# A change to a kernel

A Trainium2 kernel in Tile. Each change is traced through the code before it is run; then its result is given, and at the end why.

## The inputs

From the reference program:

~~~python
D_MODEL = 1024
BATCH = 1
SEQ = 512
DEPTH = 2
N_HEADS = 8
N_KV_HEADS = 2
HEAD_DIM = 64
ATTN_WIDTH = N_HEADS * HEAD_DIM
KV_WIDTH = N_KV_HEADS * HEAD_DIM
WINDOW = 128
BLOCK = 128
ROPE_DIM = HEAD_DIM // 4
ROPE_THETA = 500000.0
CONV_WIDTH = D_MODEL - ATTN_WIDTH
CONV_K = 3
MIX_WIDTH = ATTN_WIDTH + CONV_WIDTH
IN_WIDTH = ATTN_WIDTH + 2 * KV_WIDTH + 3 * CONV_WIDTH
SPLITS = (ATTN_WIDTH, ATTN_WIDTH + KV_WIDTH, ATTN_WIDTH + 2 * KV_WIDTH,
          ATTN_WIDTH + 2 * KV_WIDTH + CONV_WIDTH, ATTN_WIDTH + 2 * KV_WIDTH + 2 * CONV_WIDTH)
N_EXPERT_GROUPS = 4
EXPERTS_PER_GROUP = 8
N_EXPERTS = N_EXPERT_GROUPS * EXPERTS_PER_GROUP
TOP_K = 2
D_EXPERT = 512
MOE_BLOCK = 256
EPS = 1e-6
NEG_INF = -1e30
kernel_name = "hymba_style_hybrid_encoder"
_drawn_inputs = setup_inputs
def setup_inputs(seed: int = 0) -> dict:
    key = jax.random.key(seed)
    ks = jax.random.split(key, 17)
    f32 = jnp.float32
    nrm = lambda k, shape, scale: jax.random.normal(k, shape, f32) * scale
    res_scale = (2.0 * DEPTH) ** -0.5
    return {
        "x": nrm(ks[0], (BATCH, SEQ, D_MODEL), 1.0),
        "norm_mix": 1.0 + nrm(ks[1], (DEPTH, D_MODEL), 0.02),
        "w_in": nrm(ks[2], (DEPTH, D_MODEL, IN_WIDTH), D_MODEL ** -0.5),
        "attn_sink": nrm(ks[3], (DEPTH, N_HEADS), 0.5),
        "conv_w": nrm(ks[4], (DEPTH, CONV_K, CONV_WIDTH), CONV_K ** -0.5),
        "norm_attn_out": 1.0 + nrm(ks[5], (DEPTH, ATTN_WIDTH), 0.02),
        "norm_conv_out": 1.0 + nrm(ks[6], (DEPTH, CONV_WIDTH), 0.02),
        "w_out": nrm(ks[7], (DEPTH, MIX_WIDTH, D_MODEL), MIX_WIDTH ** -0.5 * res_scale),
        "norm_ffn": 1.0 + nrm(ks[8], (DEPTH, D_MODEL), 0.02),
        "w_router_group": nrm(ks[9], (DEPTH, D_MODEL, N_EXPERT_GROUPS), D_MODEL ** -0.5),
        "b_router_group": nrm(ks[10], (DEPTH, N_EXPERT_GROUPS), 0.01),
        "w_router_expert": nrm(ks[11], (DEPTH, D_MODEL, N_EXPERTS), D_MODEL ** -0.5),
        "b_router_expert": nrm(ks[12], (DEPTH, N_EXPERTS), 0.01),
        "w_expert_gate": nrm(ks[13], (DEPTH, N_EXPERTS, D_MODEL, D_EXPERT), D_MODEL ** -0.5),
        "w_expert_up": nrm(ks[14], (DEPTH, N_EXPERTS, D_MODEL, D_EXPERT), D_MODEL ** -0.5),
        "w_expert_down": nrm(ks[15], (DEPTH, N_EXPERTS, D_EXPERT, D_MODEL), D_EXPERT ** -0.5 * res_scale),
        "norm_final": 1.0 + nrm(ks[16], (D_MODEL,), 0.02),
    }
def setup_inputs(seed=0):
    import zlib
    import numpy as np
    out = dict(_drawn_inputs(seed))
    spreads = {}
    factors = {'attn_sink': 8.0,
     'norm_attn_out': 3.4,
     'norm_conv_out': 3.776,
     'norm_ffn': 2.805,
     'b_router_group': 5.68,
     'b_router_expert': 5.755,
     'norm_final': 2.864}
    for name, (base, spread) in spreads.items():
        noise = np.random.default_rng([zlib.crc32(name.encode()), seed]).standard_normal(out[name].shape)
        drawn = base * np.exp(spread * noise) if base else spread * noise
        out[name] = __import__('jax').numpy.asarray(drawn.astype(out[name].dtype))
    for name, factor in factors.items():
        out[name] = (out[name] * factor).astype(out[name].dtype)
    return out
~~~

## The kernel

This version passes the check below.

~~~python
from contextlib import ExitStack
import numpy as np
import concourse.bass as bass
import concourse.tile as tile
from concourse import mybir
from concourse._compat import with_exitstack
F32 = mybir.dt.float32
F32R = mybir.dt.float32r
BF16 = mybir.dt.bfloat16
I32 = mybir.dt.int32
AF = mybir.ActivationFunctionType
OP = mybir.AluOpType
AX = mybir.AxisListType
P = 128
D = 1024
S = 512
NT = S // P
ND = D // P
DEPTH = 2
H = 8
HD = 64
E = 32
G = 4
EG = 8
DE = 512
NEG = -1e30
EPS = 1e-6
ROPE = 16
HALF = 8
FAR = 65536.0
STATIC = 3
BLOCKS = [
    [(0, 64), (1, 64)],
    [(2, 64), (19, 32), (20, 32)],
    [(7, 64), (8, 64)],
    [(21, 32), (22, 32), (23, 32), (24, 32)],
    [(9, 64), (10, 64)],
    [(3, 128)],
    [(4, 96), (25, 32)],
    [(11, 64), (12, 64)],
    [(5, 96), (26, 32)],
    [(13, 64), (14, 64)],
    [(6, 96), (27, 32)],
    [(15, 64), (16, 64)],
    [(28, 32), (29, 32), (30, 32), (31, 32)],
    [(17, 64), (18, 64)],
]
NBLK = len(BLOCKS)
GROUPS = [[0]] + [[b, b + 1] for b in range(1, NBLK - 1, 2)] + [[NBLK - 1]]
GROUP_OF = [g for g, bs in enumerate(GROUPS) for _ in bs]
RANK, BASE, SLOTS, OFF, FIRST = [], [], [], [], []
for _b, _blk in enumerate(BLOCKS):
    FIRST.append(len(RANK))
    _o = 0
    for _r, _c in _blk:
        RANK.append(_r)
        BASE.append(_b * P + _o)
        SLOTS.append(_c)
        OFF.append(_o)
        _o += _c
    assert _o == P
assert sorted(RANK) == list(range(E)) and min(SLOTS) == 32 and RANK[:STATIC] == list(range(STATIC))
MAXB = 32
def tiles_of(off, n):
    out = []
    while n:
        w = 128 if n >= 128 else 64 if n >= 64 else 32
        out.append((off, w))
        off, n = off + w, n - w
    return out
_cols = {}
_n = 0
for _name, _w in (("id", P), ("tri", P), ("iota", S), ("tok", NT), ("base", 1), ("slots", 1), ("order", 1), ("below", E + 1),
                  ("force", E), ("first", E), ("rev", G), ("rank", 4)):
    _cols[_name] = (_n, _n + _w)
    _n += _w
C_N = _n
M_N = 2 * S + 3 * P + P
def shape_constants():
    c = np.zeros((P, C_N), np.float32)
    def put(name, v):
        a, b = _cols[name]
        c[:len(v), a:b] = v
    ones = np.ones((P, 1), np.float32)
    put("id", np.eye(P))
    put("tri", np.arange(P)[:, None] < np.arange(P)[None, :])
    put("iota", ones * np.arange(S)[None, :])
    put("tok", np.arange(P)[:, None] + P * np.arange(NT)[None, :] + 1)
    for name, v in (("base", BASE), ("slots", SLOTS), ("order", np.arange(E))):
        put(name, np.array(v)[:, None])
    put("below", np.arange(E)[:, None] < np.arange(E + 1)[None, :])
    force = (E - 1 - np.arange(E)).astype(np.float32)
    force[:STATIC] = 2.0 ** (21 - np.arange(STATIC))
    put("force", ones * force[None, :])
    put("first", np.eye(E)[:1].T * np.ones((1, E)))
    put("rev", ones * (G - np.arange(G))[None, :])
    a, _ = _cols["rank"]
    c[:E, a] = RANK
    c[:E, a + 1] = force
    c[:E, a + 2] = SLOTS
    m = np.zeros((P, M_N), np.float32)
    pos = np.arange(S, dtype=np.float32)
    inv = np.float32(500000.0) ** (-np.arange(0, ROPE, 2, dtype=np.float32) / np.float32(ROPE))
    ang = pos[:, None] * inv[None, :].astype(np.float32)
    cos, sin = np.cos(ang).astype(np.float32), np.sin(ang).astype(np.float32)
    m[:, :S] = 1.0
    for b in (0, HD):
        for d in range(HALF):
            m[b + d, 2 * S + 3 * P + b + d + HALF] = 1.0
            m[b + d + HALF, 2 * S + 3 * P + b + d] = -1.0
            for r in (b + d, b + d + HALF):
                m[r, :S] = cos[:, d]
                m[r, S:2 * S] = sin[:, d]
    qi, kj = np.arange(P)[:, None], np.arange(3 * P)[None, :]
    m[:, 2 * S:2 * S + 3 * P] = np.where(np.abs(kj - P - qi) <= P, 0.0, NEG)
    return np.concatenate([c, m], axis=1)
HEAD = "c0 c1 n0 c2 n1 t0 c3 n2 t1 n3 t2 w0 t3 w1"
R_ATT, R_CNV, R_W, R_F, R_L = 0, 4, 8, 20, 28
N4 = 34
N2 = 6
KEEP_MIX, KEEP_OUT, KEEP_ROUTE, KEEP_FIRST, KEEP_MOE = 19, 17, 4, 4, 8
class Engine:
    def __init__(self, tc, engine):
        self.tc, self.engine, self.pinned = tc, engine, False
    def __getattr__(self, name):
        fn = getattr(self.engine, name)
        return (lambda *args, **kw: self.tc.keep_in_program_order(fn(*args, **kw))) if self.pinned else fn
@with_exitstack
def trunk(ctx, tc, x_d, norm_mix, w_in, attn_sink, conv_w, norm_attn_out, norm_conv_out, w_out,
          norm_ffn, w_rg, b_rg, w_re, b_re, w_gate, w_up, w_down, norm_final, consts, out, overflow=True):
    nc = tc.nc
    V, A, T, GP = (Engine(tc, e) for e in (nc.vector, nc.scalar, nc.tensor, nc.gpsimd))
    ctx.enter_context(tc.manual_schedule(engines={mybir.EngineType.SP}))
    fix = ctx.enter_context(tc.tile_pool(name="fix", bufs=1))
    t4p = ctx.enter_context(tc.tile_pool(name="t4", bufs=N4))
    t2p = ctx.enter_context(tc.tile_pool(name="t2", bufs=N2))
    smp = ctx.enter_context(tc.tile_pool(name="sm", bufs=1))
    psp = ctx.enter_context(tc.tile_pool(name="ps", bufs=2, space=bass.MemoryType.PSUM))
    def t4(shape, dt=F32):
        return t4p.tile(list(shape), dt, name="t4", tag="t4")
    def t2(shape, dt=F32):
        return t2p.tile(list(shape), dt, name="t2", tag="t2")
    def ps(tag, shape=(P, 512)):
        return psp.tile(list(shape), F32, name=tag, tag=tag, bufs=1 if tag in "DF" else 2)
    def small(name, shape, dt=F32, bufs=1):
        return smp.tile(list(shape), dt, name=name, tag=name, bufs=bufs)
    def f(ap):
        return ap.bitcast(F32)
    todo = []
    live = {}
    mem = {"held": 0, "keep": KEEP_MIX, "routed": -1}
    expert_of = {}
    def rows(w, n):
        return w.rearrange("(k p) c -> p k c", p=P)
    def load(key, shape, src, gate=-1):
        todo.append((key, shape, src, gate))
    FT = [("k", 4), ("v", 5), (("q", 0), 0)]
    for c in range(4):
        FT += [(("u", c), 14 + c), (("c", c), 10 + c), (("b", c), 6 + c)]
        if c < 3:
            FT.append((("q", c + 1), c + 1))
    for l in range(DEPTH):
        load(("gm", l), (P, D), norm_mix[l][None, :].broadcast_to([P, D]))
        for n, (_, c) in enumerate(FT):
            load(("in", l, n), (P, ND, P), rows(w_in[l][:, c * P:(c + 1) * P], ND))
            if n == 0:
                load(("rope", l), (P, 2, S), consts[:, C_N:C_N + 2 * S].rearrange("p (a b) -> p a b", a=2))
                load(("mask", l), (P, 4 * P), consts[:, C_N + 2 * S:C_N + M_N])
        for kh in (1, 0):
            for n in range(2):
                for kk in range(2):
                    k0 = kh * 512 + kk * 256
                    load(("out", l, kh, n, kk), (P, 2, 512), rows(w_out[l][k0:k0 + 256, n * 512:(n + 1) * 512], 2))
        load(("gf", l), (P, D), norm_ffn[l][None, :].broadcast_to([P, D]))
        for blk in range(NBLK):
            os = range(FIRST[blk], FIRST[blk] + len(BLOCKS[blk]))
            part = [(kq, nm, w, o) for kq in range(4) for nm, w in (("g", w_gate), ("u", w_up)) for o in os]
            if blk:
                part.sort(key=lambda p: p[3] >= STATIC)
            for kq, nm, w, o in part:
                load((nm, l, o, kq), (P, 2, DE), (w, l, o, kq * 256, kq * 256 + 256), l if o >= STATIC else -1)
            for kq in range(4):
                for o in os:
                    load(("d", l, o, kq), (P, D), (w_down, l, o, kq * P, kq * P + P), l if o >= STATIC else -1)
    load(("gz",), (P, D), norm_final[None, :].broadcast_to([P, D]))
    todo.reverse()
    def expert(l, o):
        if (l, o) not in expert_of:
            expert_of[l, o] = nc.values_load(
                perm[l][o:o + 1, 0:1], engines=[mybir.EngineType.SP], min_val=0, max_val=E - 1,
                skip_runtime_bounds_check_because="a permutation of the experts' numbers")
        return expert_of[l, o]
    perm = {}
    def pump(most=10 ** 6):
        while most and todo and mem["held"] < N4 - mem["keep"] and todo[-1][3] <= mem["routed"]:
            key, shape, src, _ = todo.pop()
            if isinstance(src, tuple):
                w, l, o, k0, k1 = src
                if o < STATIC:
                    src = w[l, o][k0:k1]
                else:
                    src = w[l][bass.ds(expert(l, o), 1), k0:k1, :].rearrange("o p f -> (o p) f")
                if len(shape) == 3:
                    src = rows(src, shape[1])
            t = t4(shape)
            nc.sync.dma_start(t, src)
            live[key] = t
            mem["held"] += 1
            most -= 1
    def keep(n):
        mem["keep"] = n
        pump()
    def done(key):
        del live[key]
        mem["held"] -= 1
        pump()
    x = fix.tile([P, NT, D], F32, name="x")
    cst = fix.tile([P, C_N], F32, name="cst")
    npar = DEPTH * R_L
    par = t2([npar, P])
    sink = fix.tile([P, DEPTH, H], F32, name="sink")
    rb = fix.tile([P, DEPTH, G + E], F32, name="rb")
    wr = fix.tile([P, DEPTH, ND, G + E], F32, name="wr")
    def load_x(t):
        nc.sync.dma_start(x[:, t], x_d[0, t * P:(t + 1) * P, :])
    load_x(0)
    pump(1)
    nc.sync.dma_start(cst[:, :P], consts[:, :P])
    for t in range(1, NT):
        load_x(t)
    pump(6)
    nc.sync.dma_start(cst[:, P:], consts[:, P:C_N])
    for l in range(DEPTH):
        b = l * R_L
        for src, o, n in ((norm_attn_out, R_ATT, 4), (norm_conv_out, R_CNV, 4), (norm_ffn, R_F, ND)):
            nc.sync.dma_start(par[b + o:b + o + n, :], src[l].rearrange("(r p) -> r p", p=P))
        nc.sync.dma_start(par[b + R_W:b + R_W + 12, :], conv_w[l].rearrange("t (r p) -> (t r) p", p=P))
    nc.sync.dma_start(sink, attn_sink[None].broadcast_to([P, DEPTH, H]))
    pump(6)
    nc.sync.dma_start(rb[:, :, :G], b_rg[None].broadcast_to([P, DEPTH, G]))
    nc.sync.dma_start(rb[:, :, G:], b_re[None].broadcast_to([P, DEPTH, E]))
    for l in range(DEPTH):
        nc.sync.dma_start(wr[:, l, :, :G], w_rg[l].rearrange("(k p) e -> p k e", p=P))
        nc.sync.dma_start(wr[:, l, :, G:], w_re[l].rearrange("(k p) e -> p k e", p=P))
    pump()
    def C(name):
        a, b = _cols[name]
        return cst[:, a:b]
    ident, iota = C("id"), C("iota")
    onesf = fix.tile([P, 2], F32, name="onesf")
    V.memset(onesf, 1.0)
    onesb = fix.tile([P, P], BF16, name="onesb")
    V.memset(onesb, 1.0)
    manyb = fix.tile([P, E], BF16, name="manyb")
    V.memset(manyb, float(E))
    mhalf = fix.tile([P, 8], F32, name="mhalf")
    V.memset(mhalf, -0.5)
    trib = fix.tile([P, P], BF16, name="trib")
    prm = fix.tile([P, npar], F32, name="prm")
    def pin(*engines):
        for e in (V, A, T, GP):
            e.pinned = e in engines
    def late_parameters():
        pin(V, T)
        V.tensor_copy(trib, C("tri"))
        pp = ps("F", (P, P))
        T.transpose(pp[:, :npar], par, ident[:npar, :npar])
        V.tensor_copy(prm, pp[:, :npar])
        pin()
    def router_weights():
        for l in range(DEPTH):
            pin(V)
            V.tensor_tensor(wr[:, l], wr[:, l], prm[:, l * R_L + R_F:l * R_L + R_F + ND, None].to_broadcast([P, ND, G + E]),
                            op=OP.mult)
            pin()
    def transpose4(dst, srcs):
        for n, s in enumerate(srcs):
            T.transpose(dst[:, n * P:(n + 1) * P], s, ident)
    def rstd_of(ss, n, width):
        o = small("rstd", [P, 4], bufs=8)
        GP.tensor_scalar(o[:, :n], ss, 1.0 / width, EPS, op0=OP.mult, op1=OP.add)
        GP.tensor_tensor(o[:, :n], o[:, :n], mhalf[:, :n], op=OP.pow)
        return o
    def row_rstd(t):
        ss = small("ss", [P, 1], bufs=4)
        junk = t2([P, D], BF16)
        A.activation(junk, x[:, t], AF.Square, accum_out=ss)
        return rstd_of(ss, 1, D)
    def split(src, scale, hi, lo):
        if scale is None:
            A.activation(hi, src, AF.Copy)
            V.tensor_sub(lo, src, f(hi))
        else:
            A.activation(hi, src, AF.Copy, scale=scale)
            V.scalar_tensor_tensor(lo, src, scale, f(hi), op0=OP.mult, op1=OP.subtract)
    def halves(shape):
        return [[fix.tile(shape, F32R, name=f"{m}{n}", tag=f"{m}{n}") for n in range(2)] for m in ("hi", "lo")]
    wsp = {}
    def wsplit(l, n):
        hi, lo = t4([P, ND, P], F32R), t4([P, ND, P], F32R)
        split(live["in", l, n], None, hi, lo)
        wsp[n] = (hi, lo)
        done(("in", l, n))
    def mixer(l, before):
        b0 = l * R_L
        g_att, g_cnv = prm[:, b0 + R_ATT:b0 + R_ATT + 4], prm[:, b0 + R_CNV:b0 + R_CNV + 4]
        cw = prm[:, b0 + R_W:b0 + R_W + 12].rearrange("p (t c) -> p t c", t=3)
        hhi, hlo = halves([P, 4, S])
        pin(V, A, T)
        rs, hs = {}, {}
        def stage(what, t):
            if what == "c":
                before(t)
                rs[t] = row_rstd(t)
            elif what == "n":
                hs[t] = t4([P, D])
                V.scalar_tensor_tensor(hs[t], x[:, t], rs[t][:, 0:1], live["gm", l], op0=OP.mult, op1=OP.mult)
            elif what == "w":
                wsplit(l, t)
            else:
                h = hs.pop(t)
                for kh in range(2):
                    p = ps("B")
                    transpose4(p, [h[:, (kh * 4 + k) * P:(kh * 4 + k + 1) * P] for k in range(4)])
                    s = (slice(None), slice(None), slice(t * P, (t + 1) * P))
                    split(p.rearrange("p (k t) -> p k t", k=4), None, hhi[kh][s], hlo[kh][s])
        for what in HEAD.split():
            stage(what[0], int(what[1]))
        done(("gm", l))
        pin()
        rope, mask = live["rope", l], live["mask", l]
        cos, sin, rot = rope[:, 0], rope[:, 1], mask[:, 3 * P:4 * P]
        st, q, vt = {}, {}, t2([P, NT, P])
        kzt = [t4([P, 2, S]) for _ in range(2)]
        kz = {(g, hf): kzt[g][:, hf] for g in range(2) for hf in range(2)}
        qt = {}
        yc = [t4([P, 2, S]) for _ in range(2)]
        ya = [t4([P, 2, S]) for _ in range(2)]
        SM, PT, Y = {}, {}, {}
        def proj(n, p, k0, k1):
            hi, lo = wsp[n]
            for k in range(k0, k1):
                a, b = hhi[k // 4][:, k % 4], hlo[k // 4][:, k % 4]
                T.matmul(p, hi[:, k], a, start=k == 0, stop=False)
                T.matmul(p, hi[:, k], b, start=False, stop=False)
                T.matmul(p, lo[:, k], a, start=False, stop=k == ND - 1)
        def roped(p, scale):
            a, b = t2([P, S]), t2([P, S])
            A.activation(a, p, AF.Copy, scale=scale)
            w = ps("A")
            T.matmul(w, rot, a, start=True, stop=True)
            GP.tensor_mul(a, a, cos)
            V.tensor_mul(b, w, sin)
            return a, b
        def take(what, p):
            if what == "k":
                a, b = roped(p, 1.0)
                V.tensor_add(a, a, b)
                for g in range(2):
                    for hf in range(2):
                        z = kz[g, hf]
                        GP.memset(z[(1 - hf) * HD:(2 - hf) * HD], 0.0)
                        GP.tensor_copy(z[hf * HD:(hf + 1) * HD], a[g * HD:(g + 1) * HD])
            elif what == "v":
                a = t2([P, S])
                A.activation(a, p, AF.Copy)
                w = ps("A", (P, S))
                transpose4(w, [a[:, t * P:(t + 1) * P] for t in range(NT)])
                A.activation(vt, w.rearrange("p (t c) -> p t c", t=NT), AF.Copy)
            elif what[0] == "q":
                a, b = roped(p, HD ** -0.5)
                j = what[1]
                if j % 2 == 0:
                    qt[j // 2] = t4([P, 2, S])
                q[j] = qt[j // 2][:, j % 2]
                V.tensor_add(q[j], a, b)
            elif what[0] == "u":
                st["u"] = t2([P, S])
                A.activation(st["u"], p, AF.Copy)
            elif what[0] == "c":
                cu = t4([P, S + 2])
                GP.memset(cu[:, 0:1], 0.0)
                GP.memset(cu[:, S + 1:S + 2], 0.0)
                c, v = what[1], st["u"]
                V.tensor_mul(cu[:, 1:S + 1], p, v)
                A.activation(v, cu[:, 1:S + 1], AF.Copy, scale=cw[:, 1, c:c + 1])
                V.scalar_tensor_tensor(v, cu[:, 0:S], cw[:, 0, c:c + 1], v, op0=OP.mult, op1=OP.add)
                V.scalar_tensor_tensor(v, cu[:, 2:S + 2], cw[:, 2, c:c + 1], v, op0=OP.mult, op1=OP.add)
            else:
                c = what[1]
                V.tensor_mul(yc[c // 2][:, c % 2], p, st["u"])
                sums("c", c, yc[c // 2][:, c % 2])
        ssp = ps("F", (P, 2, NT))
        def sums(half, c, y):
            sq = t2([P, S])
            A.activation(sq, y, AF.Square)
            n = 0 if half == "c" else 1
            for t in range(NT):
                T.matmul(ssp[:, n, t:t + 1], sq[:, t * P:(t + 1) * P], onesf[:, 0:1], start=n == 0 and c == 0 and t == 0,
                         stop=c == 3, skip_group_check=True)
        def half_rstd(n):
            s = small("hs", [P, NT], bufs=2)
            V.tensor_copy(s, ssp[:, n])
            return rstd_of(s, NT, 512)
        def span(i):
            return max(i - 1, 0), min(i + 1, NT - 1)
        def scores(u):
            j, i = u
            k0, k1 = span(i)
            w, m0 = (k1 - k0 + 1) * P, (k0 - i + 1) * P
            nb = small("nb", [P, 4, 2], bufs=3)
            sm = t4([P, 2, 3 * P])
            for hf in range(2):
                h = 2 * j + hf
                s = ps("C")
                T.matmul(s[:, :w], q[j][:, i * P:(i + 1) * P], kz[j // 2, hf][:, k0 * P:(k1 + 1) * P],
                         start=True, stop=True)
                V.tensor_tensor_reduce(sm[:, hf, :w], s[:, :w], mask[:, m0:m0 + w], 1.0,
                                       sink[:, l, h:h + 1], OP.add, OP.max, nb[:, 0, hf:hf + 1])
            V.tensor_scalar(nb[:, 1], nb[:, 0], -1.0, None, op0=OP.mult)
            V.tensor_add(nb[:, 3], sink[:, l, 2 * j:2 * j + 2], nb[:, 1])
            for hf in range(2):
                A.activation(sm[:, hf, :w], sm[:, hf, :w], AF.Exp, bias=nb[:, 1, hf:hf + 1],
                             accum_out=nb[:, 2, hf:hf + 1])
            A.activation(nb[:, 3], nb[:, 3], AF.Exp)
            SM[u] = (sm, nb)
        def normalise(u):
            k0, k1 = span(u[1])
            w = (k1 - k0 + 1) * P
            sm, nb = SM[u]
            V.tensor_add(nb[:, 2], nb[:, 2], nb[:, 3])
            V.reciprocal(nb[:, 2], nb[:, 2])
            for hf in range(2):
                V.tensor_scalar(sm[:, hf, :w], sm[:, hf, :w], nb[:, 2, hf:hf + 1], None, op0=OP.mult)
        def turn(u):
            k0, k1 = span(u[1])
            n = k1 - k0 + 1
            sm, _ = SM.pop(u)
            pt = t4([P, 2, 3 * P])
            for hf in range(2):
                w = ps("B")
                transpose4(w, [sm[:, hf, b * P:(b + 1) * P] for b in range(n)])
                A.activation(pt[:, hf, :n * P], w[:, :n * P], AF.Copy)
            PT[u] = pt
        def values(u):
            j, i = u
            k0, k1 = span(i)
            pt = PT.pop(u)
            if i == 0:
                Y[j] = ps("D")
            g = j // 2
            for b in range(k1 - k0 + 1):
                for hf in range(2):
                    T.matmul(Y[j][hf * HD:(hf + 1) * HD, i * P:(i + 1) * P], vt[:, k0 + b, g * HD:(g + 1) * HD],
                             pt[:, hf, b * P:(b + 1) * P], start=b == 0, stop=b == k1 - k0)
            if i == NT - 1:
                V.tensor_copy(ya[j // 2][:, j % 2], Y[j])
                sums("a", j, ya[j // 2][:, j % 2])
                del Y[j], q[j]
        units = {}
        for j in range(4):
            for i in range(NT):
                units[4 + 4 * j + i] = (j, i)
        def step(n, body):
            a, b = units.get(n), units.get(n - 1)
            if a:
                scores(a)
            body[0]()
            if a:
                normalise(a)
            if b:
                turn(b)
            body[1]()
            if b:
                values(b)
        nf = len(FT)
        for n in range(nf):
            p = ps("A")
            def first():
                proj(n, p, 0, 4)
                if n + 2 < nf:
                    if n < 2:
                        pin(V, A)
                    wsplit(l, n + 2)
                    pin()
                if l == 0 and n == 2:
                    late_parameters()
                if l == 0 and n == 10:
                    router_weights()
            def second():
                proj(n, p, 4, ND)
                take(FT[n][0], p)
                del wsp[n]
            step(n, (first, second))
        done(("rope", l))
        keep(KEEP_OUT)
        yhi, ylo = halves([P, 4, S])
        for c in range(4):
            split(yc[c // 2][:, c % 2], g_cnv[:, c:c + 1], yhi[1][:, c], ylo[1][:, c])
        rc = half_rstd(0)
        wo = {}
        def osplit(kh, n, kk):
            hi, lo = t4([P, 2, S], F32R), t4([P, 2, S], F32R)
            split(live["out", l, kh, n, kk], None, hi, lo)
            wo[kh, n, kk] = (hi, lo)
            done(("out", l, kh, n, kk))
        def out_group(kh, n, t, rr):
            p = ps("A")
            s = slice(t * P, (t + 1) * P)
            for k in range(4):
                hi, lo = wo[kh, n, k // 2]
                T.matmul(p, yhi[kh][:, k, s], hi[:, k % 2], start=k == 0, stop=False)
                T.matmul(p, yhi[kh][:, k, s], lo[:, k % 2], start=False, stop=False)
                T.matmul(p, ylo[kh][:, k, s], hi[:, k % 2], start=False, stop=k == 3)
            xs = x[:, t, n * 512:(n + 1) * 512]
            V.scalar_tensor_tensor(xs, p, rr[:, t:t + 1], xs, op0=OP.mult, op1=OP.add)
        groups = [(1, n, t) for n in range(2) for t in range(NT)]
        for kk in range(2):
            osplit(1, 0, kk)
        n = nf
        while groups:
            a, b = groups.pop(0), groups.pop(0)
            if a[1:] == (0, 2):
                for kk in range(2):
                    osplit(1, 1, kk)
            step(n, (lambda: out_group(*a, rc), lambda: out_group(*b, rc)))
            n += 1
        done(("mask", l))
        for c in range(4):
            split(ya[c // 2][:, c % 2], g_att[:, c:c + 1], yhi[0][:, c], ylo[0][:, c])
        ra = half_rstd(1)
        for n in range(2):
            for kk in range(2):
                osplit(0, n, kk)
        tok = router(l)
        for t in range(NT):
            out_group(0, 0, t, ra)
            if t == NT - 1:
                tok.logits(t, 0)
            if t:
                tok(t - 1)
            out_group(0, 1, t, ra)
        keep(KEEP_ROUTE)
        tok(NT - 1)
        return tok.st
    def router(l):
        gf = live["gf", l]
        hx = {}
        L = small("L", [P, NT, G + E])
        v = small("rv", [P, 24, NT])
        w32 = t4([P, 6, NT, E])
        me, oh1, oh2, wk, ge, rks = (w32[:, n] for n in range(6))
        ab = small("ab", [P, NT, E], BF16)
        m8 = small("m8", [P, NT, 8])
        i8 = small("i8", [P, NT, 8], mybir.dt.uint32)
        rev, io32 = C("rev"), iota[:, :E]
        lg = {}
        def logits(t, kh):
            if kh == 0:
                lg[t] = ps("C", (P, G + E))
            p = ps("B")
            transpose4(p, [x[:, t, (kh * 4 + k) * P:(kh * 4 + k + 1) * P] for k in range(4)])
            xt = t2([P, 4, P])
            A.activation(xt, p.rearrange("p (k t) -> p k t", k=4), AF.Copy)
            for k in range(4):
                T.matmul(lg[t], xt[:, k], wr[:, l, kh * 4 + k], start=kh == 0 and k == 0, stop=kh == 1 and k == 3)
        def tok(t):
            rs = row_rstd(t)
            for kh in range(2):
                if t < NT - 1 or kh:
                    logits(t, kh)
            V.scalar_tensor_tensor(L[:, t], lg.pop(t), rs[:, 0:1], rb[:, l], op0=OP.mult, op1=OP.add)
            w = small("w4", [P, 3, G], bufs=2)
            V.tensor_reduce(v[:, 0, t:t + 1], L[:, t, :G], axis=AX.X, op=OP.max)
            V.scalar_tensor_tensor(w[:, 0], L[:, t, :G], v[:, 0, t:t + 1], rev, op0=OP.is_ge, op1=OP.mult)
            V.tensor_reduce(v[:, 3, t:t + 1], w[:, 0], axis=AX.X, op=OP.max)
            V.tensor_scalar(w[:, 1], rev, v[:, 3, t:t + 1], 1.0, op0=OP.is_equal, op1=OP.subtract)
            V.scalar_tensor_tensor(me[:, t].rearrange("p (g e) -> p g e", g=G), w[:, 1, :, None].to_broadcast([P, G, EG]),
                                   -NEG, L[:, t, G:].rearrange("p (g e) -> p g e", g=G), op0=OP.mult, op1=OP.add)
            V.max(m8[:, t], me[:, t])
            V.max_index(i8[:, t], m8[:, t], me[:, t])
            V.tensor_scalar(oh1[:, t], io32, i8[:, t, 0:1], None, op0=OP.is_equal)
            V.scalar_tensor_tensor(ab[:, t], io32, i8[:, t, 1:2], oh1[:, t], op0=OP.is_equal, op1=OP.add)
            V.tensor_scalar(oh2[:, t], io32, i8[:, t, 1:2], None, op0=OP.is_equal)
            h = t4([P, D])
            if t % 2 == 0:
                n = 1 - t // 2
                hx[t // 2] = [fix.tile([P, 2, D], F32R, name=f"{m}{n}", tag=f"{m}{n}") for m in ("hi", "lo")]
            hi, lo = (m[:, t % 2] for m in hx[t // 2])
            if t < NT - 1:
                V.scalar_tensor_tensor(h, x[:, t], rs[:, 0:1], gf, op0=OP.mult, op1=OP.mult)
                A.activation(hi, h, AF.Copy)
                (GP if t < 2 else V).tensor_sub(lo, h, f(hi))
                return
            cut = [slice(n * 512, (n + 1) * 512) for n in range(2)]
            for s in cut:
                A.activation(h[:, s], x[:, t, s], AF.Copy, scale=rs[:, 0:1])
                GP.tensor_mul(h[:, s], h[:, s], gf[:, s])
            for s in cut:
                A.activation(hi[:, s], h[:, s], AF.Copy)
                GP.tensor_sub(lo[:, s], h[:, s], f(hi[:, s]))
            done(("gf", l))
        tok.logits = logits
        tok.st = dict(hx=hx, L=L, v=v, oh1=oh1, oh2=oh2, wk=wk, me=me, ge=ge, rks=rks, ab=ab, m8=m8)
        return tok
    def route(l, q, first):
        ab, v, rks, ge, sv = q["ab"], q["v"], q["rks"], q["ge"], q["me"]
        a0 = _cols["rank"][0]
        kc, kr = ps("A", (P, 4)), ps("A", (P, E))
        T.matmul(kc[:E, 0:1], ident[:E, :E], cst[:E, a0 + 1:a0 + 2], start=True, stop=False)
        T.matmul(kr[:E], C("first")[:E], C("force")[:E], start=True, stop=False)
        for t in range(NT):
            T.matmul(kc[:E, 0:1], ab[:, t], manyb[:, 0:1], start=False, stop=t == NT - 1)
        for t in range(NT):
            T.matmul(kr[:E], manyb, ab[:, t], start=False, stop=t == NT - 1)
        rk = ps("D", (P, NT, E))
        n0 = len(BLOCKS[0])
        far = small("far", [P, NT, n0])
        oh = t4([P, NT, P], F32R)
        for t in range(NT):
            for u in range(t):
                T.matmul(rk[:, t], onesb, ab[:, u], start=u == 0, stop=False)
            T.matmul(rk[:, t], trib, ab[:, t], start=t == 0, stop=True)
            V.scalar_tensor_tensor(far[:, t], ab[:, t, :n0], -FAR, rk[:, t, :n0], op0=OP.mult, op1=OP.add)
            for e in range(n0):
                V.tensor_scalar(oh[:, t, OFF[e]:OFF[e] + SLOTS[e]], iota[:, :SLOTS[e]], far[:, t, e:e + 1], FAR,
                                op0=OP.subtract, op1=OP.is_equal)
        q["oh"] = oh
        rest = first()
        sc = small("sc", [E, 8])
        V.tensor_copy(sc[:, 0:1], kc[:E, 0:1])
        above = small("above", [E, E], BF16)
        V.tensor_scalar(above, kr[:E], sc[:, 0:1], None, op0=OP.is_lt)
        rp = ps("B", (P, E))
        T.matmul(rp, onesb[:E], above, start=True, stop=True)
        mt = small("mt", [E, E])
        V.tensor_scalar(mt, rp[:E], cst[:E, a0:a0 + 1], None, op0=OP.is_equal)
        pf = small("pf", [E, E])
        V.tensor_tensor(pf, mt, iota[:E, :E], op=OP.mult)
        V.tensor_reduce(sc[:, 1:2], pf, axis=AX.X, op=OP.add)
        pm = small("perm", [E, 1], I32, bufs=2)
        V.tensor_copy(pm, sc[:, 1:2])
        perm[l] = pm
        rest()
        V.tensor_copy(rks, rk)
        bp = ps("A", (P, 3, E))
        for n, name in enumerate(("slots", "base", "order")):
            T.matmul(bp[:, n], C(name)[:E].to_broadcast([E, P]), mt, start=True, stop=True)
        bc = [bp[:, n, None, :].to_broadcast([P, NT, E]) for n in range(3)]
        V.tensor_tensor(ge, rks, bc[0], op=OP.is_ge)
        V.scalar_tensor_tensor(sv, ge, FAR, rks, op0=OP.mult, op1=OP.add)
        V.tensor_tensor(sv, sv, bc[1], op=OP.add)
        for t in range(NT):
            for n, oh in ((0, q["oh1"]), (1, q["oh2"])):
                V.tensor_tensor_reduce(q["wk"][:, t], sv[:, t], oh[:, t], 1.0, 0.0, OP.mult, OP.add, v[:, 16 + n, t:t + 1])
        rows_b = small("rowsb", [P, 2, E])
        V.tensor_copy(rows_b[:, 0], bp[:, 0])
        V.tensor_copy(rows_b[:, 1], bp[:, 2])
        q.update(sc=sc, mt=mt, rows=rows_b)
    def gates(q):
        v, wk, m8 = q["v"], q["wk"], q["m8"]
        def col(n):
            return v[:, n, :]
        w = small("g4", [P, NT, G])
        V.tensor_tensor(w, q["L"][:, :, :G], v[:, 0, :, None].to_broadcast([P, NT, G]), op=OP.subtract)
        A.activation(w, w, AF.Exp)
        V.tensor_tensor(col(8), m8[:, :, 1], m8[:, :, 0], op=OP.subtract)
        A.activation(col(8), col(8), AF.Exp)
        V.tensor_reduce(col(1), w, axis=AX.X, op=OP.add)
        V.reciprocal(col(2), col(1))
        V.tensor_scalar(col(9), col(8), 1.0, None, op0=OP.add)
        V.reciprocal(col(9), col(9))
        V.tensor_tensor(col(10), col(2), col(9), op=OP.mult)
        V.tensor_tensor(col(11), col(10), col(8), op=OP.mult)
        gt = small("gt", [P, NT, E])
        io32 = iota[:, None, :E].to_broadcast([P, NT, E])
        ob = q["rows"][:, 1, None, :].to_broadcast([P, NT, E])
        for n, oh in ((0, q["oh1"]), (1, q["oh2"])):
            V.tensor_tensor(wk, oh, ob, op=OP.mult)
            V.tensor_reduce(col(18 + n), wk, axis=AX.X, op=OP.add)
            V.tensor_tensor(wk, io32, v[:, 18 + n, :, None].to_broadcast([P, NT, E]), op=OP.is_equal)
            V.tensor_tensor(gt if n == 0 else wk, wk, v[:, 10 + n, :, None].to_broadcast([P, NT, E]), op=OP.mult)
        V.tensor_add(gt, gt, wk)
        sq = small("sq", [P, len(GROUPS) - 1, 2, NT])
        for g in range(1, len(GROUPS)):
            GP.tensor_scalar(sq[:, g - 1], v[:, 16:18, :], -float(GROUPS[g][0] * P), None, op0=OP.add)
        return gt, sq
    def past(q):
        v, oh1, oh2, wk, ab = (q[n] for n in ("v", "oh1", "oh2", "wk", "ab"))
        def col(n):
            return v[:, n, :]
        sc = q["sc"]
        cn = ps("B", (P, 4))
        a0 = _cols["rank"][0]
        for t in range(NT):
            T.matmul(cn[:E, 0:1], ab[:, t], onesb[:, 0:1], start=t == 0, stop=t == NT - 1)
        T.matmul(cn[:E, 1:2], q["mt"], cst[:E, a0 + 2:a0 + 3], start=True, stop=True)
        V.tensor_copy(sc[:, 3:4], cn[:E, 1:2])
        V.tensor_tensor(sc[:, 2:3], cn[:E, 0:1], sc[:, 3:4], op=OP.subtract)
        V.tensor_scalar(sc[:, 5:6], sc[:, 2:3], 0.0, None, op0=OP.is_gt)
        for b in range(1, 4):
            V.tensor_scalar(sc[:, 6:7], sc[:, 2:3], float(P * b), None, op0=OP.is_gt)
            V.tensor_tensor(sc[:, 5:6], sc[:, 5:6], sc[:, 6:7], op=OP.add)
        nbb = t2([E, P])
        V.tensor_copy(nbb, sc[:, 5:6].to_broadcast([E, P]))
        bp = ps("B", (P, E + 1))
        T.matmul(bp, nbb, C("below")[:E], start=True, stop=True)
        bs = small("bs", [P, E + 1])
        V.tensor_copy(bs, bp)
        rb_ = small("rowso", [P, E])
        V.scalar_tensor_tensor(rb_, bs[:, :E], float(P), q["rows"][:, 0], op0=OP.mult, op1=OP.subtract)
        V.tensor_scalar(rb_, rb_, 1.0, None, op0=OP.add)
        ov = q["me"]
        V.tensor_tensor(ov, q["rks"], rb_[:, None, :].to_broadcast([P, NT, E]), op=OP.add)
        V.tensor_tensor(ov, ov, q["ge"], op=OP.mult)
        for n, oh in ((0, oh1), (1, oh2)):
            V.tensor_tensor(wk, oh, ov, op=OP.mult)
            V.tensor_reduce(col(20 + n), wk, axis=AX.X, op=OP.add)
            V.tensor_scalar(col(20 + n), col(20 + n), -1.0, None, op0=OP.add)
        eb = t4([1, MAXB, E])
        V.tensor_tensor(eb, bs[0:1, None, 1:E + 1].to_broadcast([1, MAXB, E]),
                        iota[0:1, :MAXB, None].to_broadcast([1, MAXB, E]), op=OP.is_le)
        et = small("et", [1, MAXB])
        V.tensor_reduce(et, eb, axis=AX.X, op=OP.add)
        V.tensor_scalar(et, et, float(E - 1), None, op0=OP.min)
        ni = small("ni", [1, 4], I32)
        V.tensor_copy(ni[:, 0:1], bs[0:1, E:E + 1])
        return et, ni
    def spill(l, q, et, ni):
        hx, v = q["hx"], q["v"]
        def col(n):
            return v[:, n, :]
        jc = small("jc", [P, 1])
        V.memset(jc, 0.0)
        nblk = nc.values_load(ni[0:1, 0:1], min_val=0, max_val=MAXB,
                              skip_runtime_bounds_check_because="an expert's slots are 32 at least: fewer blocks than experts")
        wbuf = [t4([P, D]) for _ in range(4)]
        with tc.If(nblk > 0), tc.For_i(0, nblk, 1):
            e1 = small("e1", [1, MAXB])
            V.tensor_scalar(e1, iota[0:1, :MAXB], jc[0:1, 0:1], None, op0=OP.is_equal)
            V.tensor_tensor(e1, e1, et, op=OP.mult)
            ef = small("ef", [1, 1])
            V.tensor_reduce(ef, e1, axis=AX.X, op=OP.add)
            ei = small("ei", [1, 1], I32)
            V.tensor_copy(ei, ef)
            ev = nc.values_load(ei[0:1, 0:1], engines=[mybir.EngineType.SP], min_val=0, max_val=E - 1,
                                skip_runtime_bounds_check_because="an expert's number, at most 31")
            sl = small("sl", [P, 2, NT])
            js = small("js", [P, 1])
            V.tensor_scalar(js, jc, float(P), None, op0=OP.mult)
            for n in range(2):
                V.tensor_scalar(sl[:, n], col(20 + n), js, None, op0=OP.subtract)
            oh = t2([P, NT, P], F32R)
            og = t2([P, NT, P])
            wk1 = t2([P, NT, P])
            for t in range(NT):
                V.tensor_scalar(oh[:, t], iota[:, :P], sl[:, 0, t:t + 1], None, op0=OP.is_equal)
                V.tensor_scalar(wk1[:, t], iota[:, :P], sl[:, 1, t:t + 1], None, op0=OP.is_equal)
                V.tensor_scalar(og[:, t], f(oh[:, t]), v[:, 10, t:t + 1], None, op0=OP.mult)
                V.scalar_tensor_tensor(og[:, t], wk1[:, t], v[:, 11, t:t + 1], og[:, t], op0=OP.mult, op1=OP.add)
                V.tensor_tensor(oh[:, t], f(oh[:, t]), wk1[:, t], op=OP.add)
            hg = t4([P, ND, P])
            for c in range(ND):
                p = ps("B")
                for t in range(NT):
                    for n, hp in enumerate(hx[t // 2]):
                        T.matmul(p[:, :P], hp[:, t % 2, c * P:(c + 1) * P], oh[:, t],
                                 start=t == 0 and n == 0, stop=t == NT - 1 and n == 1)
                V.tensor_copy(hg[:, c], p[:, :P])
            pg, pu = ps("A"), ps("A")
            for k in range(ND):
                w = wbuf[k % 4].rearrange("p (a b) -> p a b", a=2)
                for n, src in ((0, w_gate), (1, w_up)):
                    nc.sync.dma_start(w[:, n], src[l][bass.ds(ev, 1), k * P:(k + 1) * P, :].rearrange("o p f -> (o p) f"))
                T.matmul(pg, hg[:, k], w[:, 0], start=k == 0, stop=k == ND - 1)
                T.matmul(pu, hg[:, k], w[:, 1], start=k == 0, stop=k == ND - 1)
            a = wk1.rearrange("p t s -> p (t s)")
            A.activation(a, pg, AF.Silu)
            V.tensor_mul(a, a, pu)
            p = ps("B")
            transpose4(p, [a[:, c * P:(c + 1) * P] for c in range(4)])
            at = t2([P, 4, P])
            V.tensor_copy(at, p.rearrange("p (c t) -> p c t", c=4))
            py = [ps("C"), ps("C")]
            for c in range(4):
                w = wbuf[c]
                nc.sync.dma_start(w, w_down[l][bass.ds(ev, 1), c * P:(c + 1) * P, :].rearrange("o p f -> (o p) f"))
                for n in range(2):
                    T.matmul(py[n], at[:, c], w[:, n * 512:(n + 1) * 512], start=c == 0, stop=c == 3)
            y = t4([P, D])
            for n in range(2):
                V.tensor_copy(y[:, n * 512:(n + 1) * 512], py[n])
            for t in range(NT):
                p = ps("B")
                T.transpose(p[:, :P], og[:, t], ident)
                ot = wk1[:, t]
                V.tensor_copy(ot, p[:, :P])
                for n in range(2):
                    pc = ps("C")
                    T.matmul(pc, ot, y[:, n * 512:(n + 1) * 512], start=True, stop=True)
                    xs = x[:, t, n * 512:(n + 1) * 512]
                    V.tensor_add(xs, xs, pc)
            V.tensor_scalar(jc, jc, 1.0, None, op0=OP.add)
    def moe(l, before):
        hg, tg, yy, ohq = {}, {}, {}, {}
        st = {}
        def onehot(g, s):
            oh = t4([P, NT, len(GROUPS[g]) * P], F32R)
            for t in range(NT):
                io = iota[:, :oh.shape[2]]
                V.tensor_scalar(oh[:, t], io, s(0, t), None, op0=OP.is_equal)
                V.scalar_tensor_tensor(oh[:, t], io, s(1, t), f(oh[:, t]), op0=OP.is_equal, op1=OP.add)
            ohq[g] = oh
        def gather_one(g):
            b, = GROUPS[g]
            oh, hs = ohq[g], t4([P, D])
            hg[b] = t4([P, ND, P])
            pn = [ps("F"), ps("C")]
            for t in range(NT):
                for n in range(2):
                    for m, hp in enumerate(st["hx"][t // 2]):
                        T.matmul(pn[n], oh[:, t], hp[:, t % 2, n * 512:(n + 1) * 512],
                                 start=t == 0 and m == 0, stop=t == NT - 1 and m == 1)
            def rest():
                for n in range(4):
                    s = slice(n * 256, (n + 1) * 256)
                    A.activation(hs[:, s], pn[n // 2][:, n % 2 * 256:(n % 2 + 1) * 256], AF.Copy)
                    p = ps("B", (P, 2, P))
                    for c in range(2):
                        T.transpose(p[:, c], hs[:, (2 * n + c) * P:(2 * n + c + 1) * P], ident)
                    A.activation(hg[b][:, 2 * n:2 * n + 2], p, AF.Copy)
            return rest
        def gather(g, c0, c1):
            bs = GROUPS[g]
            if c0 == 0:
                for b in bs:
                    hg[b] = t4([P, ND, P])
            oh = ohq[g]
            for c in range(c0, c1, 2):
                p = ps("B", (P, 2, 256))
                for cc in range(2):
                    for t in range(NT):
                        for m, hp in enumerate(st["hx"][t // 2]):
                            T.matmul(p[:, cc], hp[:, t % 2, (c + cc) * P:(c + cc + 1) * P], oh[:, t],
                                     start=t == 0 and m == 0, stop=t == NT - 1 and m == 1)
                for j, b in enumerate(bs):
                    A.activation(hg[b][:, c:c + 2, :], p[:, :, j * P:(j + 1) * P], AF.Copy)
        def slots(g):
            oh = ohq.pop(g)
            for j, b in enumerate(GROUPS[g]):
                m, o0 = len(BLOCKS[b]), FIRST[b]
                p = ps("B", (P, 8))
                for t in range(NT):
                    T.matmul(p[:, 0:1], f(oh[:, t, j * P:(j + 1) * P]), C("tok")[:, t:t + 1], start=t == 0, stop=t == NT - 1)
                for t in range(NT):
                    T.matmul(p[:, 1:1 + m], f(oh[:, t, j * P:(j + 1) * P]), st["gt"][:, t, o0:o0 + m],
                             start=t == 0, stop=t == NT - 1)
                a = small("tg", [P, 2], bufs=4)
                V.tensor_scalar(a[:, 0:1], p[:, 0:1], -1.0, None, op0=OP.add)
                for i in range(m):
                    for s, w in tiles_of(OFF[o0 + i], SLOTS[o0 + i]):
                        V.tensor_copy(a[s:s + w, 1:2], p[s:s + w, 1 + i:2 + i])
                tg[b] = a
        def block(b, between):
            os = range(FIRST[b], FIRST[b] + len(BLOCKS[b]))
            pieces = [(o, s, w) for o in os for s, w in tiles_of(OFF[o], SLOTS[o])]
            pg, pu = ps("A"), ps("A")
            for kq in range(4):
                for nm, p in (("g", pg), ("u", pu)):
                    for k in range(2):
                        for o, s, w in pieces:
                            T.matmul(p[s:s + w], hg[b][:, kq * 2 + k, s:s + w], live[nm, l, o, kq][:, k],
                                     start=kq == 0 and k == 0, stop=kq == 3 and k == 1)
                    for o in os:
                        done((nm, l, o, kq))
                between.get(kq, lambda: None)()
            del hg[b]
            a = t2([P, DE])
            A.activation(a, pg, AF.Silu)
            V.tensor_mul(a, a, pu)
            between.get("a", lambda: None)()
            p = ps("B")
            transpose4(p, [a[:, c * P:(c + 1) * P] for c in range(4)])
            at = t2([P, 4, P])
            A.activation(at, p.rearrange("p (c t) -> p c t", c=4), AF.Copy)
            between.get("y", lambda: None)()
            py = [ps("C"), ps("C")]
            for c in range(4):
                for n in range(2):
                    for o, s, w in pieces:
                        T.matmul(py[n][s:s + w], at[:, c, s:s + w], live["d", l, o, c][:, n * 512:(n + 1) * 512],
                                 start=c == 0, stop=c == 3)
                for o in os:
                    done(("d", l, o, c))
            yhi, ylo = t4([P, D], F32R), t4([P, D], F32R)
            for n in range(2):
                s = slice(n * 512, (n + 1) * 512)
                split(py[n], tg[b][:, 1:2], yhi[:, s], ylo[:, s])
            gm = t2([P, S], F32R)
            V.tensor_scalar(gm, iota, tg[b][:, 0:1], None, op0=OP.is_equal)
            yy[b] = (yhi, ylo, gm)
        def combine(b, ts=range(NT), tags="DF"):
            yhi, ylo, gm = yy[b]
            for t in ts:
                for n in range(2):
                    s = slice(n * 512, (n + 1) * 512)
                    p = ps(tags[n])
                    T.matmul(p, gm[:, t * P:(t + 1) * P], yhi[:, s], start=True, stop=False)
                    T.matmul(p, gm[:, t * P:(t + 1) * P], ylo[:, s], start=False, stop=True)
                    V.tensor_add(x[:, t, s], x[:, t, s], p)
        q = mixer(l, before)
        st["hx"] = q["hx"]
        def first():
            ohq[0] = q["oh"]
            return gather_one(0)
        route(l, q, first)
        mem["routed"] = l
        keep(KEEP_FIRST)
        st["gt"], sq = gates(q)
        for b in range(NBLK):
            if b == 1:
                over = past(q)
                mem["keep"] = KEEP_MOE
            if b == NBLK - 1:
                mem["keep"] = KEEP_MIX
            g = GROUP_OF[b]
            btw = {}
            if b:
                btw[0] = lambda: combine(b - 1)
            if b == 0:
                btw["a"] = lambda: slots(0)
            if g + 1 < len(GROUPS):
                if b == GROUPS[g][0]:
                    btw[1] = lambda: onehot(g + 1, lambda m, t: sq[:, g, m, t:t + 1])
                if b == GROUPS[g][-1]:
                    if len(GROUPS[g + 1]) == 1:
                        btw[2] = lambda: gather_one(g + 1)()
                    else:
                        btw[2 if b else 3] = lambda: gather(g + 1, 0, 4)
                        btw[3 if b else "a"] = (lambda: gather(g + 1, 4, ND)) if b else lambda: (slots(0), gather(g + 1, 4, ND))
                    btw["y"] = lambda: slots(g + 1)
            block(b, btw)
        if overflow:
            spill(l, q, *over)
        return lambda t: combine(NBLK - 1, [t], ("DF", "AA")[t % 2])
    def nothing(t):
        pass
    before = nothing
    for l in range(DEPTH):
        before = moe(l, before)
    gz = live[("gz",)]
    for t in range(NT):
        before(t)
        rs = row_rstd(t)
        o = t4([P, D])
        V.scalar_tensor_tensor(o, x[:, t], rs[:, 0:1], gz, op0=OP.mult, op1=OP.mult)
        nc.sync.dma_start(out[0, t * P:(t + 1) * P, :], o)
_INS = ["x", "norm_mix", "w_in", "attn_sink", "conv_w", "norm_attn_out", "norm_conv_out", "w_out", "norm_ffn",
        "w_router_group", "b_router_group", "w_router_expert", "b_router_expert", "w_expert_gate", "w_expert_up",
        "w_expert_down", "norm_final"]
_OUTS = [((1, S, D), "float32")]
def build(shapes, **kw):
    import concourse.bacc as _bacc
    nc = _bacc.Bacc("TRN2", target_bir_lowering=False, num_devices=1)
    args = []
    for name in _INS + ["consts"]:
        args.append(nc.dram_tensor(f"in_{name}_dram", shapes[f"in_{name}_dram"], F32, kind="ExternalInput").ap())
    for i, (shape, dtype) in enumerate(_OUTS):
        args.append(nc.dram_tensor(f"out_{i}_dram", shape, mybir.dt.from_np(np.dtype(dtype)), kind="ExternalOutput").ap())
    with tile.TileContext(nc, schedule_with_timeline_sim=True) as tc:
        trunk(tc, *args, **kw)
    return nc
def kernel(**inputs):
    from concourse.bass_utils import run_bass_kernel_spmd as _run
    arrays = {f"in_{name}_dram": np.ascontiguousarray(inputs[name]) for name in _INS}
    arrays["in_consts_dram"] = shape_constants()
    nc = build({k: a.shape for k, a in arrays.items()})
    res = _run(nc, [arrays], core_ids=[0])
    return res.results[0]["out_0_dram"]
~~~

## The check

Each version is built for the chip and then run in the instruction-level simulator with its race detector on. The run must end, and the outputs must be finite and agree with the reference within bounds. A version can fail by a data race, a semaphore race, a deadlock, NaN or inf, wrong values, a read of memory that it has not written, or a refusal by the build. The simulator fills memory that was never written with NaN and refuses most reads of bytes that still belong to an earlier tile. Tile gives a tile its slot at its first write; tiles of one tag take their slots in the order in which the code first writes them, while other ready work may be reordered; a deadlock over slots is found when the kernel is built. The race detector takes semaphore waits and drains, with what follows from them, as order. Queue order serves between TensorE's matmuls and transposes, except in the row-tile case below; on another engine it does not order a compute instruction's write after an earlier compute instruction's read, whatever the distance. It also counts as data races, when nothing orders them, two engines on one PSUM bank and 32-partition quadrant, reads included; two matmuls from different row tiles of one tiling mode into one bank and quadrant; and two Pool instructions in which different Q7 cores both read or both write the same 16 partitions, the cores being counted from each operand's start partition. A wait on an engine's compute instruction covers its earlier compute instructions. Most reads of SBUF or PSUM bytes last written under another tensor's name are refused, padding included.

## Change 1, to the kernel above

~~~diff
--- before.py
+++ after.py
@@ -247,14 +247,12 @@
         a, b = _cols[name]
         return cst[:, a:b]
     ident, iota = C("id"), C("iota")
-    onesf = fix.tile([P, 2], F32, name="onesf")
-    V.memset(onesf, 1.0)
+    onesf = fix.tile([P, 1], F32, name="onesf")
+    V.memset(onesf, 1.0 / 512)
     onesb = fix.tile([P, P], BF16, name="onesb")
     V.memset(onesb, 1.0)
     manyb = fix.tile([P, E], BF16, name="manyb")
     V.memset(manyb, float(E))
-    mhalf = fix.tile([P, 8], F32, name="mhalf")
-    V.memset(mhalf, -0.5)
     trib = fix.tile([P, P], BF16, name="trib")
     prm = fix.tile([P, npar], F32, name="prm")
     def pin(*engines):
@@ -276,16 +274,15 @@
     def transpose4(dst, srcs):
         for n, s in enumerate(srcs):
             T.transpose(dst[:, n * P:(n + 1) * P], s, ident)
-    def rstd_of(ss, n, width):
+    def rstd_of(mean, n):
         o = small("rstd", [P, 4], bufs=8)
-        GP.tensor_scalar(o[:, :n], ss, 1.0 / width, EPS, op0=OP.mult, op1=OP.add)
-        GP.tensor_tensor(o[:, :n], o[:, :n], mhalf[:, :n], op=OP.pow)
+        GP.tensor_scalar(o[:, :n], mean, EPS, -0.5, op0=OP.add, op1=OP.pow)
         return o
     def row_rstd(t):
         ss = small("ss", [P, 1], bufs=4)
         junk = t2([P, D], BF16)
-        A.activation(junk, x[:, t], AF.Square, accum_out=ss)
-        return rstd_of(ss, 1, D)
+        A.activation(junk, x[:, t], AF.Square, scale=D ** -0.5, accum_out=ss)
+        return rstd_of(ss, 1)
     def split(src, scale, hi, lo):
         if scale is None:
             A.activation(hi, src, AF.Copy)
@@ -396,12 +393,10 @@
             A.activation(sq, y, AF.Square)
             n = 0 if half == "c" else 1
             for t in range(NT):
-                T.matmul(ssp[:, n, t:t + 1], sq[:, t * P:(t + 1) * P], onesf[:, 0:1], start=n == 0 and c == 0 and t == 0,
+                T.matmul(ssp[:, n, t:t + 1], sq[:, t * P:(t + 1) * P], onesf, start=n == 0 and c == 0 and t == 0,
                          stop=c == 3, skip_group_check=True)
         def half_rstd(n):
-            s = small("hs", [P, NT], bufs=2)
-            V.tensor_copy(s, ssp[:, n])
-            return rstd_of(s, NT, 512)
+            return rstd_of(ssp[:, n], NT)
         def span(i):
             return max(i - 1, 0), min(i + 1, NT - 1)
         def scores(u):
~~~

### Trace

Step 1. The hunks in order.
- Hunk 1: `onesf` shrinks from [P, 2] to [P, 1] and holds 1/512 instead of 1.0. The tile `mhalf` and its memset go.
- Hunk 2: `rstd_of(ss, n, width)` becomes `rstd_of(mean, n)`. Two Pool instructions become one `GP.tensor_scalar` with `op0=OP.add, op1=OP.pow`. `row_rstd` puts `scale=D ** -0.5` into the Square activation. Tags touched: `rstd` (bufs 8), `ss` (bufs 4), `t2`.
- Hunk 3: in `sums` the moving operand is `onesf` whole instead of `onesf[:, 0:1]`. `half_rstd` drops the tile `hs` and its `V.tensor_copy(s, ssp[:, n])`, and calls `rstd_of(ssp[:, n], NT)`. The PSUM tile `ssp`, tag `F`, is touched.

Step 2. `onesf` and its readers. The only reader printed is the matmul in `sums`: stationary `sq[:, t * P:(t + 1) * P]`, [128, 128], moving `onesf`, [128, 1], output `ssp[:, n, t:t + 1]`, [128, 1]. The shapes agree. The value 1/512 is 2^-9, exact in fp32, so each product is a clean scaling. The sum over four channel tiles of 128 gives 512 channels, so `ssp` now holds the mean of squares over the half. The writer of `onesf` is `V.memset(onesf, 1.0 / 512)`, ahead of the mixers. No name `onesf` is left that expects 1.0: `past` uses `onesb`, `route` uses `onesb` and `manyb`. This place closes.

Step 3. `mhalf`. Its only reader was the removed `GP.tensor_tensor(..., mhalf[:, :n], op=OP.pow)`. No other line names it, so no dangling name is left.

Step 4. `row_rstd` by number. Does the scale land inside the square? ScalarE computes func(scale * in + bias), so Square gives (x/32)^2 = x^2/1024, since 1024 ** -0.5 is 0.03125 exactly. `accum_out=ss` then holds the mean over D. `rstd_of(ss, 1)` computes (mean + 1e-6)^(-0.5), which is what the earlier code had after multiplying by 1/1024 and adding EPS. `junk` is bf16, but the accumulator takes the fp32 results, and `junk` is not read. The values agree.

Step 5. The single Pool instruction on the `row_rstd` path. Its input is `ss`, an SBUF tile [128, 1] from the pool `smp`. Its output is `o[:, :1]`, SBUF. Both scalars are immediates. `OP.pow` was already carried by a Pool tensor_tensor; here it is the second op of a tensor_scalar, with the order (in + EPS) then power -0.5, which is the wanted one. The write of `ss` on ScalarE is a cross-engine dependency that Tile covers with a semaphore. The removed instruction was the in-place second Pool step; nothing else waited on it except readers of `o`, which now depend on the one remaining write. The reads by V of `rs[t][:, 0:1]` stay as they were.

Step 6. The same helper on the `half_rstd` path. Where does its operand live?
- `ssp = ps("F", (P, 2, NT))`.
- `ps` returns `psp.tile(list(shape), F32, name=tag, tag=tag, ...)`.
- `psp` is `tc.tile_pool(name="ps", bufs=2, space=bass.MemoryType.PSUM)`.

So `ssp[:, 0]` is a PSUM view [128, 4] in the one `F` bank. In the earlier text `V.tensor_copy(s, ssp[:, n])` moved it to the SBUF tile `hs`, and the Pool instruction read `hs`. Now `return rstd_of(ssp[:, n], NT)` hands the view to `GP.tensor_scalar(o[:, :n], mean, EPS, -0.5, ...)`.

Could `GP` be some other engine? `V, A, T, GP = (Engine(tc, e) for e in (nc.vector, nc.scalar, nc.tensor, nc.gpsimd))`, and `Engine.__getattr__` forwards the call to `nc.gpsimd` whether pinned or not. It is not `nc.any`, so no engine pick moves it to VectorE.

The Trainium skill's PSUM page states that GpSimd has no PSUM read or write port, and that a GpSimd op with a PSUM operand fails the verifier with "GPSIMD Instructions cannot access PSUM". The operand is therefore illegal for this engine, and no line copies it first.

Step 7. Is the line reached on every build? `mixer(l, before)` is traced for l = 0 and 1. After the loop over the 15 entries of `FT`, `rc = half_rstd(0)` runs without a condition, then `ra = half_rstd(1)`. For l = 0, n = 0 the instruction is `tensor_scalar(o[:, :4], ssp[:, 0], 1e-6, -0.5)`. No flag such as `overflow` guards it. It is traced during construction of the kernel, before any simulation.

Step 8. The remaining points around `ssp`. Were the instruction allowed, the values would be right: `ssp[:, 0]` holds means from `sums("c", ...)`, four columns each written by four matmuls. The accumulation flags did not change: one `start` at n == 0, c == 0, t == 0, with the other columns overwriting on their cleared bits. The attention half still accumulates in the same bank after the first read, at the earliest from `values` on; Tile would order that pair as it did for the copy. The tag `F` has one buffer, and its next users (`gather_one`) come after `half_rstd(1)`. No slot cycle arises from the longer hold, since `ra` is traced before `route`.

Step 9. Space: `mhalf`, `hs` and one column of `onesf` are gone, so SBUF only shrinks.

Step 10. Weighing. The arithmetic of the three folds holds up, and no race or slot trouble came out of steps 2 to 9. The one fault is the PSUM operand on a Pool instruction in `half_rstd`. It is independent of schedule and is met while the kernel is built, ahead of anything the simulator could report. The forecast is a refusal by the build at `GP.tensor_scalar(o[:, :n], mean, EPS, -0.5, ...)` with `mean = ssp[:, 0]`.

Verdict before the run: the build refuses it (chance of passing: 3 in 100).

### Result

The version was refused by the build.

~~~text
AssertionError: tensor_scalar on nc.gpsimd: op0=add and op1=pow must each be one of bypass, add, subtract, mult, max, min, is_equal, is_gt, is_ge, is_le, is_lt, the Pool engine's TENSOR_SCALAR op set (neuron-cc: NCC_IXCG966 "Instruction engine check failed (Pool)"; a bit-vector op pair is a Vector-engine-only form there, NCC_IBIR766). not_equal and the bit-vector ops run on nc.vector.tensor_scalar; divide, pow, mod and abs_max on neither engine's tensor_scalar
  line 325, in mixer: stage(what[0], int(what[1]))
  line 311, in stage: rs[t] = row_rstd(t)
  line 285, in row_rstd: return rstd_of(ss, 1)
  line 279, in rstd_of: GP.tensor_scalar(o[:, :n], mean, EPS, -0.5, op0=OP.add, op1=OP.pow)
~~~

## Trying a fix

The message rejects `op0=add` with `op1=pow` on `nc.gpsimd`: `pow` is outside the Pool `TENSOR_SCALAR` op set, and the message says neither engine's `tensor_scalar` has it. Hunk 2 set this off by folding the exponent into `GP.tensor_scalar(o[:, :n], mean, EPS, -0.5, ...)`; the original used `pow` only in a Pool `tensor_tensor` with `mhalf`. Step 5 assumed that support carried over. The call through `row_rstd` at line 325 comes first, so the PSUM operand `ssp[:, n]` of step 6 is not yet reached. A repair has to supply a tensor exponent, so `mhalf` returns; an engine that reads both `ss` and `ssp` lets `hs` stay removed. VectorE can add `EPS` from either memory, and Pool then raises the SBUF tile `o` to the power. The folded scales stay and `hs` stays removed.

~~~diff
--- before.py
+++ after.py
@@ -254,4 +254,6 @@
     manyb = fix.tile([P, E], BF16, name="manyb")
     V.memset(manyb, float(E))
+    mhalf = fix.tile([P, 8], F32, name="mhalf")
+    V.memset(mhalf, -0.5)
     trib = fix.tile([P, P], BF16, name="trib")
     prm = fix.tile([P, npar], F32, name="prm")
@@ -277,5 +279,6 @@
     def rstd_of(mean, n):
         o = small("rstd", [P, 4], bufs=8)
-        GP.tensor_scalar(o[:, :n], mean, EPS, -0.5, op0=OP.add, op1=OP.pow)
+        V.tensor_scalar(o[:, :n], mean, EPS, None, op0=OP.add)
+        GP.tensor_tensor(o[:, :n], o[:, :n], mhalf[:, :n], op=OP.pow)
         return o
     def row_rstd(t):
~~~

VectorE supports the add from SBUF and PSUM, and Pool regains the `tensor_tensor` form that the original passed with, so both illegal instructions go. The factors 1/32 and 1/512 are powers of two, so values should hold. `mhalf` takes its old space. The new risk is one more VectorE instruction in the pinned head, waiting for the Square; program order there gives it only earlier producers, and eight `rstd` slots remain. A slot cycle looks unlikely. Chance of passing: 90 in 100.

The patched version passed the check.

The run confirms that the patched version passes; it was not run on a chip. The patch cures the fault and gives up the removal of `mhalf` and the fold of the add and the power into one instruction. No run tested `ssp` as an operand of a Pool instruction, or any hunk alone. "one more VectorE instruction in the pinned head" is false: `HEAD` has c0 to c3, so four per mixer. "`row_rstd` at line 325" is line 311; 325 calls `stage`. "A repair has to supply a tensor exponent" is too strict: VectorE's `reciprocal` followed by a `Sqrt` activation on ScalarE would need no exponent, though no run tried it.

## Why change 1 failed

The refusal rests on the operation, by a rule that the message supplies: each op of a Pool `tensor_scalar` must be in its listed set. Before the change, `mhalf` kept the power in `tensor_tensor`. A second fault lay behind it, not run: the Trainium skill's PSUM page gives Pool no access to PSUM, and `V.tensor_copy(s, ssp[:, n])` had kept that operand in SBUF.

On a chip. The build refuses this version, so no program exists and nothing reaches a chip.

The trace in hindsight. The outcome came by a wrong cause: a build refusal was foreseen, but for the PSUM operand in `half_rstd`. Step 5 held the deciding line and closed it with "`OP.pow` was already carried by a Pool tensor_tensor", which says nothing of `tensor_scalar`. Step 10 is false in "The one fault is the PSUM operand" and, for this refusal, in "with `mean = ssp[:, 0]`": `mean` was `ss`. Step 7 says "the 15 entries of `FT`"; the count is 3 + 12 + 3 = 18. Step 6 is sound by the PSUM page, but the refused build stopped before that line and does not test it; in the patched version VectorE reads `ssp`.

To carry over. When an op moves into a `tensor_scalar`, as when two instructions are fused into one, check each op against the set allowed for that instruction form on that engine; pow accepted in `tensor_tensor` does not carry over. When the fusion also drops a copy, check the memory of the operand that Pool now reads.
